# A change to a kernel

A Trainium2 kernel in raw Bass. Each change is traced through the code before it is run; then its result is given, and at the end why.

## The inputs

From the reference program:

~~~python
D_MODEL = 1024
BATCH = 1
SEQ = 256
DEPTH = 2
EPS = 1e-6
A_HEADS = 4
A_DK = 128
A_DV = 128
A_CONV = 4
A_CHUNK = 64
A_W = A_HEADS * A_DK
B_HEADS = 4
B_DK = 128
B_DV = 128
B_CHUNK = 64
B_W = B_HEADS * B_DK
C_PAIRS = ((128, 1), (512, 4), (2048, 16))
C_GROUPS = 3
C_HEADS = 4
C_DH = 128
C_BLOCK = 128
C_W = C_HEADS * C_DH
REL_BUCKETS = 32
REL_MAX_DIST = 2048
D_FF = 2816
N_EXPERTS = 8
TOP_K = 2
D_FF_EXPERT = 3584
IN_SPLITS = (3 * A_W, A_HEADS, A_HEADS, A_HEADS * A_DV,
             B_W, B_W, B_HEADS * B_DV, B_HEADS * B_DV,
             3 * C_GROUPS * C_W,
             3 * D_MODEL)
D_IN = 3 * A_W + 2 * A_HEADS + A_HEADS * A_DV + 2 * B_W + 2 * B_HEADS * B_DV + 3 * C_GROUPS * C_W + 3 * D_MODEL
kernel_name = "hybrid_deltanet_hgrn2_dilated_moe"
_drawn_inputs = setup_inputs
def setup_inputs(seed: int = 0) -> dict:
    key = jax.random.key(seed)
    ks = jax.random.split(key, 26)
    f32 = jnp.float32
    n_dense = (DEPTH + 1) // 2
    n_moe = DEPTH // 2
    def nrm(k, shape, fan_in):
        return jax.random.normal(k, shape, f32) * (fan_in ** -0.5)
    def gain(k, shape):
        return 1.0 + 0.02 * jax.random.normal(k, shape, f32)
    dt = jnp.exp(jax.random.uniform(ks[5], (DEPTH, A_HEADS), f32, math.log(0.001), math.log(0.1)))
    return {
        "x": jax.random.normal(ks[0], (BATCH, SEQ, D_MODEL), f32),
        "w_in": nrm(ks[1], (DEPTH, D_MODEL, D_IN), D_MODEL),
        "norm_mix": gain(ks[2], (DEPTH, D_MODEL)),
        "conv_a": nrm(ks[3], (DEPTH, A_CONV, 3 * A_W), A_CONV),
        "a_log": jnp.log(jax.random.uniform(ks[4], (DEPTH, A_HEADS), f32, 1.0, 16.0)),
        "dt_bias": dt + jnp.log(-jnp.expm1(-dt)),
        "gnorm_a": gain(ks[6], (DEPTH, A_DV)),
        "lb_logits": jax.random.normal(ks[7], (DEPTH, B_W), f32),
        "gnorm_b": gain(ks[8], (DEPTH, B_DV)),
        "qnorm_c": gain(ks[9], (DEPTH, C_GROUPS, C_DH)),
        "knorm_c": gain(ks[10], (DEPTH, C_GROUPS, C_DH)),
        "rel_bias": 0.2 * jax.random.normal(ks[11], (REL_BUCKETS, C_GROUPS * C_HEADS), f32),
        "w_br_a": nrm(ks[12], (DEPTH, A_HEADS * A_DV, D_MODEL), A_HEADS * A_DV),
        "w_br_b": nrm(ks[13], (DEPTH, B_HEADS * B_DV, D_MODEL), B_HEADS * B_DV),
        "w_br_c": nrm(ks[14], (DEPTH, C_W, D_MODEL), C_W),
        "w_out": nrm(ks[15], (DEPTH, D_MODEL, D_MODEL), D_MODEL),
        "norm_ffn": gain(ks[16], (DEPTH, D_MODEL)),
        "ffn_w1": nrm(ks[17], (n_dense, D_MODEL, D_FF), D_MODEL),
        "ffn_w3": nrm(ks[18], (n_dense, D_MODEL, D_FF), D_MODEL),
        "ffn_w2": nrm(ks[19], (n_dense, D_FF, D_MODEL), D_FF),
        "router": nrm(ks[20], (n_moe, D_MODEL, N_EXPERTS), D_MODEL),
        "moe_w1": nrm(ks[21], (n_moe, N_EXPERTS, D_MODEL, D_FF_EXPERT), D_MODEL),
        "moe_w3": nrm(ks[22], (n_moe, N_EXPERTS, D_MODEL, D_FF_EXPERT), D_MODEL),
        "moe_w2": nrm(ks[23], (n_moe, N_EXPERTS, D_FF_EXPERT, D_MODEL), D_FF_EXPERT),
    }
def setup_inputs(seed=0):
    import zlib
    import numpy as np
    out = dict(_drawn_inputs(seed))
    spreads = {}
    factors = {'gnorm_b': 3.368, 'qnorm_c': 8.0, 'knorm_c': 8.0, 'gnorm_a': 3.386, 'rel_bias': 3.654}
    for name, (base, spread) in spreads.items():
        noise = np.random.default_rng([zlib.crc32(name.encode()), seed]).standard_normal(out[name].shape)
        drawn = base * np.exp(spread * noise) if base else spread * noise
        out[name] = __import__('jax').numpy.asarray(drawn.astype(out[name].dtype))
    for name, factor in factors.items():
        out[name] = (out[name] * factor).astype(out[name].dtype)
    return out
~~~

## The kernel

This version passes the check below. Parts that the changes do not touch are left out, as marked.

~~~python
import math
from contextlib import ExitStack, contextmanager
import concourse.bass as bass
import numpy as np
from concourse import mybir
F32 = mybir.dt.float32
F32R = mybir.dt.float32r
I32 = mybir.dt.int32
U32 = mybir.dt.uint32
ALU = mybir.AluOpType
ACT = mybir.ActivationFunctionType
AX = mybir.AxisListType
P = 128
T = 256
TT = T // P
D = 1024
# ... lines 17 to 27 left out
E = 8
FF, FFE = 2816, 3584
SUB = 256
# ... lines 31 to 42 left out
U_GATES, U_C, U_BR, U_OUT, U_FF = 16, 28, 46, 52, 56
U_DENSE = 3 * (FF // SUB)
LAYER_U = (0, U_FF + U_DENSE)
U_END = LAYER_U[1] + U_FF
STEPS_DENSE = FF // SUB
SUBE = 512
STEPS_EXPERT = FFE // SUBE
UNITS_EXPERT = 6 * STEPS_EXPERT
N_ROW_LOADS = 7
EXPERT_R = STEPS_EXPERT
PAIRS = E // 2
SPREAD = E - 1
K_ID, K_LE, K_GT, K_M0, K_MT, K_N = 0, 1, 2, 3, 4, 11
LEVELS = 7
R_CONV, R_LB, R_GA, R_GB, R_QN, R_KN, R_FN, R_N = 0, 96, 104, 106, 108, 114, 120, 128
DIST = 384
def shape_constants():
# ... lines 60 to 64 left out
    masks = np.stack([t.astype(np.float32) for t in tiles], 1)
# ... lines 66 to 78 left out
    return masks, buckets
class Signal:
    def __init__(self, ctx, nc, name, per_layer=1, ahead=0):
        self.sem = ctx.enter_context(nc.semaphore(name))
# ... lines 83 to 85 left out
    def count(self, n):
        return n + self.ahead
class Program:
# ... lines 89 to 99 left out
    def loop(self, eng, trips, steps, rounds=1):
        with eng.Fori(0, trips) as i:
# ... lines 102 to 105 left out
            assert self.n - n == steps, f"{self.n - n} steps in a turn, not {steps}"
            assert self.u - u == 6 * rounds, f"{self.u - u} units in a turn"
            self.turn, self.rounds = turn, r
        self.n, self.u = n + trips * steps, u + trips * 6 * rounds
def build(ctx, nc, dram):
    cursor = nc.sbuf_base + (-nc.sbuf_base) % 128
    def sb(name, shape, dtype=F32, at=None):
        nonlocal cursor
        size = int(np.prod(shape[1:])) * 4
# ... lines 115 to 117 left out
        assert at + size <= nc.sbuf_usable_end, (name, at + size - nc.sbuf_usable_end)
        return nc.alloc_sbuf_tensor_at(name, shape, dtype, offset=at)
# ... lines 120 to 128 left out
    consts = sb("consts", [P, K_N, P])
# ... lines 130 to 142 left out
    ident, le, gt = consts[:, K_ID, :], consts[:, K_LE, :], consts[:, K_GT, :]
# ... lines 144 to 162 left out
    hn = sb("hn", [P, TT, D], at=c0)
# ... lines 164 to 184 left out
    rows = sb("rows", [P, P], at=u0)
# ... lines 186 to 212 left out
    PS = ctx.enter_context(nc.psum_tensor("PS", [P, 8, 512], F32))
# ... lines 214 to 221 left out
    unit_used = signal("unit_used")
    act_step = signal("act_step")
    dve_step = signal("dve_step")
    x_here = [signal(f"x_here{t}") for t in range(TT)]
    first_here = signal("first_here")
    masks_here = signal("masks_here")
    rows_here = signal("rows_here")
# ... lines 229 to 351 left out
    e_rows_here = signal("e_rows_here")
# ... lines 353 to 369 left out
    def wide(ap, n):
        return ap.unsqueeze(2).broadcast_to([P, ap.shape[1], n])
    def over(ap, m):
        return ap.unsqueeze(1).broadcast_to([P, m, ap.shape[1]])
    ones = ones_t[:, :]
# ... lines 375 to 377 left out
    def p_kept(lv, c):
        return c if lv == 1 else 4 * lv - 5 + 2 * c
    block = ctx.enter_context(nc.Block())
    @block.tensor
    def _(pe):
        prog = Program(None)
        for sig in (c_Td, e_done, pickT_done, f_gT):
            pe.sem_inc(sig.sem, sig.ahead)
        def products(out, a_hi, a_lo, b_hi, b_lo, first, last):
            pe.matmul(out, a_hi, b_hi, start=first, stop=False, skip_group_check=True)
            pe.matmul(out, a_hi, b_lo, start=False, stop=False, skip_group_check=True)
            return pe.matmul(out, a_lo, b_hi, start=False, stop=last, skip_group_check=True)
        def unit_ready(k=0):
            pe.wait_ge(hi_made.sem, prog.unit(1 + k))
            pe.wait_ge(lo_made.sem, prog.unit(1 + k))
            return hi[(prog.u + k) % SPLIT], lo[(prog.u + k) % RAW]
# ... lines 394 to 406 stand in the diff
                    turn(1, 2 * j)
                    turn(1, 2 * j + 1).then_inc(turned.sem, 1)
        def input_ready(L, idx, k):
            if k % 2 == 0:
                pe.wait_ge(actT_lo_made.sem, actT_lo_made.at(L, idx + k // 2))
        def group_T(pair, halves=(0, 1), hold=False, first_of=None):
            for half in halves:
                w_hi, w_lo = unit_ready()
                for ct in range(4):
                    if hold and ct == 2:
                        pe.wait_ge(params_kept.sem, 5)
                    out = PS[:, 2 * pair + ct // 2, (ct % 2) * T:(ct % 2 + 1) * T]
                    for k in range(4):
                        a = half * 4 + k
                        if first_of is not None and ct == 0:
                            input_ready(first_of, 0, k)
# ... lines 423 to 438 left out
        def group_part(pair, half, t):
            w_hi, w_lo = unit_ready()
            for k in range(4):
                a = half * 4 + k
                ins = products(PS[:, 2 * pair + t, :],
                               actT_hi[:, a, t * P:(t + 1) * P], actT_lo[:, a, t * P:(t + 1) * P],
                               unit_view(w_hi, 4)[:, k, :], unit_view(w_lo, 4)[:, k, :],
                               first=half == 0 and k == 0, last=half == 1 and k == 3)
            if t == TT - 1:
                unit_over(ins)
        def heads(fn):
            for h in range(H):
                ins = fn(h)
            return ins
        def mm(out, a, b, first=True, last=True):
# ... lines 454 to 463 stand in the diff
        def parameters():
            pe.wait_ge(table_here.sem, 33)
            for g in range(GROUPS):
                ins = pe.matmul(PS[0:H, 1 + g, 0:DIST], table[:, g * H:(g + 1) * H], picks[:, g, :],
                                start=True, stop=True)
# ... lines 469 to 476 stand in the diff
                               actT_hi[:, k, :], actT_lo[:, k, :], first=k == 0, last=k == KT - 1)
            ins.then_inc(n_done.sem, 1)
        def turn_narrow(b, w):
            pe.wait_ge(n_kept.sem, w + 1)
            for t in range(TT):
                ins = pe.transpose(PS[:, b, 8 * t:8 * t + 8], narrow[:, t * P:(t + 1) * P], ident[0:8, 0:8])
# ... lines 483 to 490 stand in the diff
            pe.wait_ge(actT_lo_made.sem, actT_lo_made.at(L, 3))
            pe.wait_ge(ab_split.sem, 2)
            narrow_product(7, L)
            group_T(0, (1,))
            if L == 0:
                pe.wait_ge(params_kept.sem, 5)
            turn_narrow(4, L).then_inc(ab_done.sem, 1)
            group_T(1)
            pe.wait_ge(a_raw.sem, a_raw.at(L, 5))
            group_T(0)
            pe.wait_ge(a_raw.sem, a_raw.at(L, 11))
            group_nat(1)
            pe.wait_ge(ab_read.sem, ab_read.at(L))
            if L == 0:
                pe.wait_ge(masks_here.sem, 16)
            pe.wait_ge(a_g.sem, a_g.at(L))
            mm(PS[:, 4, 0:H], gt, a_s[:, 8, 0:H])
            mm(PS[:, 4, H:2 * H], le, a_s[:, 8, H:2 * H]).then_inc(a_cum.sem, 1)
# ... lines 509 to 516 left out
        def deltanet(L):
# ... lines 518 to 529 left out
            for n, (made, c, src, b) in enumerate(((a_qn, 0, t_x, 4), (a_qn, 1, t_x, 7),
                                                   (a_kn, 0, k_nat, 5), (a_kn, 1, k_nat, 0))):
                pe.wait_ge(made.sem, made.at(L, c))
                heads(lambda h: pe.transpose(PS[:, b, hs(h)], src[:, c, h, :], ident)).then_inc(a_back.sem, 1)
            pe.wait_ge(a_v.sem, a_v.at(L, 1))
            for n, (b, lhs, rhs) in enumerate(((6, le, t_m), (1, le, t_m), (2, gt, t_n), (3, gt, t_n))):
# ... lines 536 to 538 left out
                mm(PS[:, b, :], lhs, rhs[:, n % 2].rearrange("p h j -> p (h j)")).then_inc(a_dec.sem, 1)
            qT, kT = a_act[:, 0:H, :], a_act[:, H:2 * H, :]
            pe.wait_ge(a_T.sem, a_T.at(L, 3))
            for n, (b, c, rhs) in enumerate(((4, 0, kT), (7, 1, kT), (5, 0, qT), (0, 1, qT))):
                heads(lambda h: mm(PS[:, b, hs(h)], kT[:, h, c * P:(c + 1) * P],
# ... lines 544 to 550 left out
            def off_by_x(lv, c):
                pe.wait_ge(a_No.sem, a_No.at(L, 2 * lv - 3 + c if lv > 1 else 0))
                pe.wait_ge(a_X.sem, a_X.at(L, 2 * lv - 3 + c if lv > 1 else 0))
                heads(lambda h: mm(PS[:, 4 + c, hs(h)], t_w[:, c, h, :], t_x[:, c, h, :])).then_inc(a_P.sem, 1)
# ... lines 555 to 557 left out
            for lv in range(1, LEVELS - 1):
                for c in range(TT):
                    pe.wait_ge(a_kept.sem, a_kept.at(L, p_kept(lv, c)))
                    heads(lambda h: mm(PS[:, 6 + c, hs(h)], t_y[:, c, h, :], t_m[:, c, h, :])).then_inc(a_XP.sem, 1)
# ... lines 562 to 565 left out
            for c in range(TT):
                pe.wait_ge(a_kept.sem, a_kept.at(L, p_kept(LEVELS - 1, c)))
                heads(lambda h: mm(PS[:, c, hs(h)], t_m[:, c, h, :], t_y[:, c, h, :])).then_inc(a_XT.sem, 1)
            pe.wait_ge(a_r0.sem, a_r0.at(L))
            pe.wait_ge(a_Y.sem, a_Y.at(L, 1))
            heads(lambda h: mm(PS[:, 4, hs(h)], t_y[:, 0, h, :], t_w[:, 0, h, :])).then_inc(a_vn.sem, 1)
            pe.wait_ge(a_vc.sem, a_vc.at(L, 0))
            pe.wait_ge(a_kg.sem, a_kg.at(L))
            heads(lambda h: mm(PS[:, 5, hs(h)], t_v[:, 0, h, :], t_x[:, 0, h, :])).then_inc(a_S.sem, 1)
            pe.wait_ge(a_attn.sem, a_attn.at(L, 1))
            pe.wait_ge(gate_tanh.sem, gate_tanh.at(L, 2))
            heads(lambda h: mm(PS[:, 2, hs(h)], attn[:, 0, h, :], t_x[:, 0, h, :])).then_inc(a_o.sem, 1)
            pe.wait_ge(a_Sc.sem, a_Sc.at(L))
            heads(lambda h: mm(PS[:, 6, hs(h)], kT[:, h, P:T], t_x[:, 1, h, :])).then_inc(a_kS.sem, 1)
            heads(lambda h: mm(PS[:, 7, hs(h)], qT[:, h, P:T], t_x[:, 1, h, :])).then_inc(a_qS.sem, 1)
# ... lines 581 to 583 left out
            heads(lambda h: mm(PS[:, 4, hs(h)], t_y[:, 1, h, :], t_w[:, 1, h, :])).then_inc(a_vn.sem, 1)
            pe.wait_ge(a_vc.sem, a_vc.at(L, 1))
            heads(lambda h: mm(PS[:, 3, hs(h)], attn[:, 1, h, :], t_m[:, 0, h, :])).then_inc(a_o.sem, 1)
# ... lines 587 to 590 left out
        def turn_output(L, br, src):
            pe.wait_ge(o_made.sem, o_made.at(L, br))
            for h in range(H):
                for t in range(TT):
                    a = src[:, t, h, :] if len(src.shape) == 4 else src[:, t, hs(h)]
# ... lines 596 to 599 left out
        def hgrn(L):
            units = iter([(g, half) for g in range(1, 6) for half in range(2)])
            for n in range(LEVELS + 2):
                pe.wait_ge(b_qk.sem, b_qk.at(L, n))
                if n == LEVELS + 1:
                    pe.wait_ge(g_tanh.sem, g_tanh.at(L, 4))
                    heads(lambda h: mm(PS[:, 0, hs(h)], b_ke[:, h, 0:P], b_qe[:, h, P:T])).then_inc(b_att.sem, 1)
                else:
# ... lines 608 to 611 left out
                    for c in range(TT):
                        for h in range(H):
                            t = slice(c * P, (c + 1) * P)
                            ins = mm(PS[:, pair + c, hs(h)], k[:, h, t], q[:, h, t])
                    ins.then_inc(b_att.sem, 1)
                for _ in range(1 if n else 2):
# ... lines 618 to 622 left out
            for h in range(H):
                mm(PS[:, 4, hs(h)], b_attn[:, 0, h, :], b_i[:, 0, hs(h)])
                mm(PS[:, 5, hs(h)], b_attn[:, 1, h, :], b_i[:, 1, hs(h)], last=False)
                ins = mm(PS[:, 5, hs(h)], b_attn[:, 2, h, :], b_i[:, 0, hs(h)], first=False)
            ins.then_inc(b_od.sem, 1)
        def dilated(L):
            pe.wait_ge(g_tanh.sem, g_tanh.at(L, 5))
            with prog.loop(pe, GROUPS, 0) as g:
                pe.wait_ge(c_nm.sem, c_nm.count(L * 6 + 2 * g))
                group_nat(0)
                group_nat(1)
                def turn_c(j):
                    pe.wait_ge(c_nm.sem, c_nm.count(L * 6 + 2 * g + j + 1))
                    pe.wait_ge(c_Te.sem, c_Te.count(L * 6 + 2 * g + j))
# ... lines 637 to 642 left out
                pe.wait_ge(c_vc.sem, c_vc.count(L * 3 + g))
# ... lines 644 to 648 left out
            def scores(n):
# ... lines 650 to 655 left out
                for g in range(GROUPS):
                    out = PS[:, g // 2, (g % 2) * T:(g % 2) * T + keys]
                    ins = mm(out, c_qT[:, g * H + h, t * P:(t + 1) * P], c_kT[:, g * H + h, 0:keys])
# ... lines 659 to 667 left out
            def values(n):
# ... lines 669 to 675 left out
                for m, (g, s) in enumerate(tiles(n)):
                    ins = mm(PS[:, 2 + n % 2, 0:P], c_pT[:, m * P:(m + 1) * P],
# ... lines 678 to 758 left out
        def route(t, half):
# ... lines 760 to 763 left out
            for k in range(4 * half, 4 * half + 4):
                ins = mm(PS[:, 2 * t, 0:E], xT[:, t, k, :], router_g[:, k, :], first=k == 0, last=k == KT - 1)
# ... lines 766 to 780 left out
        def dense():
            turn_input(fn, 1, 0, 4)
            def up(m, s, first=False):
                pe.wait_ge(f_gm.sem, f_gm.count(m - 1))
# ... lines 785 to 795 left out
            def down(m, s, first=False, last=False):
                pe.wait_ge(f_lo.sem, f_lo.count(m + 1))
# ... lines 798 to 820 left out
        def gather(n):
            pe.wait_ge(norm_made.sem, norm_made.at(1, 5))
            pe.wait_ge(pick_made.sem, 2 * n + 2)
            for k in range(KT):
                for t in range(TT):
                    ins = mm(PS[:, 6 + k // 4, (k % 4) * P:(k % 4 + 1) * P],
# ... lines 827 to 829 left out
        def find_rows(n):
            pe.wait_ge(pick_made.sem, 2 * n + 2)
            for t in range(TT):
                ins = mm(PS[:, 3, T:T + 1], pick[:, t, :], ids[:, t:t + 1], first=t == 0, last=t == TT - 1)
            ins.then_inc(row_done.sem, 1)
        def turn_rows(n):
            pe.wait_ge(e_rows_here.sem, 16 * n)
# ... lines 837 to 841 left out
        def scatter(n):
            pe.wait_ge(pickT_made.sem, n - SPREAD + 1)
            pe.wait_ge(y_lo_made.sem, y_lo_made.count(n - SPREAD + 1))
            for t in range(TT):
                for half in range(2):
                    for part, src in enumerate((y_hi, y_lo)):
                        ins = pe.matmul(PS[:, 4 + 2 * t + half, :], pickT[:, t, :],
                                        src[:, half * 512:(half + 1) * 512], start=part == 0, stop=part == 1)
                ins.then_inc(s_done.sem, 1)
        def scatter_last(n, turn):
            pe.wait_ge(pickT_made.sem, n - SPREAD + 1)
            for half in range(2):
                if half:
                    pe.wait_ge(y_lo_made.sem, y_lo_made.count(n - SPREAD + 1))
                else:
                    pe.wait_ge(y_lo_half.sem, turn + 1)
                for t in range(TT):
                    for part, src in enumerate((y_hi, y_lo)):
                        ins = pe.matmul(PS[:, 4 + 2 * t + half, :], pickT[:, t, :],
                                        src[:, half * 512:(half + 1) * 512], start=part == 0, stop=part == 1)
                    ins.then_inc((s_done if half else s_half).sem, 1)
        def expert(n, s, turn, first, last):
            base = STEPS_DENSE + STEPS_EXPERT * n
# ... lines 865 to 873 left out
            def turn_f(m):
                pe.wait_ge(f_gm.sem, f_gm.count(m + 1))
# ... lines 876 to 878 left out
            def down(m, first=False, last=False, parts=(0, 1), buf=0):
                pe.wait_ge(f_lo.sem, f_lo.count(m + 1))
# ... lines 881 to 898 left out
            pe.wait_ge(e_lo_made.sem, e_lo_made.count(2 * n + 2))
# ... lines 900 to 912 left out
            if turn and not first:
                pe.wait_ge(s_read.sem, s_read.count((n - SPREAD) * 2 - 1))
# ... lines 915 to 923 left out
            with prog.loop(pe, STEPS_EXPERT - 4, 0) as i:
                step(base + 3 + i)
            if not last:
                if turn and not first:
                    pe.wait_ge(s_read.sem, s_read.count((n - SPREAD) * 2))
# ... lines 929 to 932 left out
            m = base + STEPS_EXPERT - 1
# ... lines 934 to 942 left out
        def experts(turn):
            if turn:
                pe.wait_ge(s_read.sem, s_read.count(2))
# ... lines 946 to 957 left out
        def moe():
# ... lines 959 to 965 left out
            mm(PS[:, 1, 0:E], le, r_t[:, 12, 0:E])
            mm(PS[:, 1, E:2 * E], le, r_t[:, 12, E:2 * E], last=False)
            mm(PS[:, 1, E:2 * E], ones, r_t[:, 12, 0:E], first=False)
            mm(PS[:, 1, 2 * E:3 * E], ones, r_t[:, 12, 0:E], last=False)
            mm(PS[:, 1, 2 * E:3 * E], ones, r_t[:, 12, E:2 * E], first=False).then_inc(r_done.sem, 1)
# ... lines 971 to 979 left out
    def _(act):
# ... lines 981 to 984 left out
        def prep(count):
            for _ in range(count):
                slot = prog.u % RAW
                arrived = 16 * (prog.u // RAW + 1)
                act.wait_ge(raw_full[slot].sem, arrived if prog.rounds is None else arrived + prog.rounds * 16)
                if prog.u >= SPLIT:
                    act.wait_ge(unit_used.sem, prog.unit(1 - SPLIT))
                act.activation(hi[prog.u % SPLIT][:, :], raw[slot][:, :], COPY).then_inc(hi_made.sem, 1)
                prog.u += 1
        def used(L, n):
            act.wait_ge(unit_used.sem, LAYER_U[L] + n)
        def rsqrt_of(out, in_, scale, bias_out, sig):
            act.activation(out, in_, LN, bias=eps_t, scale=scale).then_inc(act_step.sem, 1)
            act.wait_ge(act_step.sem, prog.step())
            act.activation(out, out, EXP, bias=bias_out, scale=-0.5).then_inc(sig.sem, 1)
        def load_tables():
            act.preload_act_table_set(LN_EXP_SET)
        def norm_scale(L, phase, t):
# ... lines 1003 to 1009 stand in the diff
            act.wait_ge(act_step.sem, prog.step())
            act.activation(ln, ss, LN, bias=eps_t, scale=1.0 / D).then_inc(act_step.sem, 1)
            act.wait_ge(act_step.sem, prog.step())
            act.activation(r, ln, EXP, scale=-0.5).then_inc(norm_r.sem, 1)
        def load(dst, src, sig):
# ... lines 1015 to 1032 stand in the diff
            act.wait_ge(ab_here.sem, 48)
            act.activation(ab_hi[:, :, :, :], ab[:, 0:DEPTH, :, :], COPY).then_inc(ab_split.sem, 1)
        def parameters():
            act.wait_ge(params_done.sem, 3)
            act.activation(by_dist[:, :, :], PS[0:H, 1:1 + GROUPS, 0:DIST], COPY).then_inc(params_kept.sem, 1)
            for a, z, scale in ((R_CONV, R_LB, 0.5), (R_LB, R_GA, 1.0), (R_GA, R_QN, 0.5), (R_QN, R_N, 1.0)):
                act.activation(small[:, a:z], PS[:, 3, DIST + a:DIST + z], COPY, scale=scale).then_inc(params_kept.sem, 1)
            act.wait_ge(params_kept.sem, 5)
            act.wait_ge(par_here.sem, 32)
            act.activation(a_rate[:, :, :], a_par[:, 0, :, :], EXP).then_inc(lb_e.sem, 1)
        def turn_input(idx, L, b):
            for j in range(4):
                act.wait_ge(turned.sem, turned.at(L, idx + j))
                act.activation(actT_hi[:, 2 * j:2 * j + 2, :].rearrange("p a b -> p (a b)"),
                               PS[:, b + j, :], COPY).then_inc(actT_hi_made.sem, 1)
        def narrow_kept(b, w):
            act.wait_ge(n_done.sem, w + 1)
            act.activation(narrow[:, :], PS[0:8, b, 0:T], COPY).then_inc(n_kept.sem, 1)
        def mixer(L):
            if L:
                prep(2)
                load_tables()
# ... lines 1055 to 1057 left out
            turn_input(0, L, 0 if L else 4)
# ... lines 1059 to 1066 left out
            def conv_in(g):
# ... lines 1068 to 1070 left out
                for b in range(2):
# ... lines 1072 to 1074 left out
                    for n in range(2):
                        col = R_CONV + (L * TAPS + TAPS - 1) * CT + ct + n
# ... lines 1077 to 1113 left out
            load_tables()
# ... lines 1115 to 1117 left out
        def flat(t):
            return t[:, :, :, :].rearrange("p a b c -> p (a b c)") if len(t.shape) == 4 else \
# ... lines 1120 to 1182 left out
        def output_norm(L, br, src, tmp, made):
            load_tables()
            act.wait_ge(made.sem, made.at(L, made.per_layer - 1))
            act.activation(flat(tmp), flat(src), SQ).then_inc(o_sq.sem, 1)
# ... lines 1187 to 1190 left out
        def turn_output(L, br):
            act.wait_ge(o_T.sem, o_T.at(L, 2 * br + 1))
            col = (R_GA, R_GB)[br] + L
# ... lines 1194 to 1224 left out
        def dilated(L):
            act.wait_ge(o_made.sem, o_made.at(L, 1))
            with prog.loop(act, GROUPS, 2) as g:
                u = LAYER_U[L] + U_C + 6 * g
                def square(j):
                    act.wait_ge(unit_used.sem, u + 2 * j + 2)
                    act.wait_ge(c_ss.sem, c_ss.count(L * 6 + 2 * g + j))
                    act.activation(flat(c_sq), bank(2 * j, 2 * j + 1), SQ).then_inc(c_sqd.sem, 1)
                    act.wait_ge(c_ss.sem, c_ss.count(L * 6 + 2 * g + j + 1))
                    rsqrt_of(stat[:, 8:16], stat[:, 0:8], 1.0 / P, zero_t, c_r)
                def turned_c(j):
                    act.wait_ge(c_Td.sem, c_Td.count(L * 6 + 2 * g + j + 1))
                    dst = (c_qT, c_kT)[j]
                    col = (R_QN, R_KN)[j] + L * GROUPS
                    out, src = dst[:, bass.ds(g * H, H), :].rearrange("p a b -> p (a b)"), bank(4, 5)
                    if j == 0:
                        out, src = (ap.rearrange("p (n i) -> p n i", i=P) for ap in (out, src))
                        src = src[:, :, ::-1]
                    act.activation(out, src, COPY, scale=small[:, bass.ds(g + col, 1)]).then_inc(c_Te.sem, 1)
# ... lines 1244 to 1249 left out
                act.wait_ge(unit_used.sem, u + 6)
# ... lines 1251 to 1295 left out
        def dense():
            load_tables()
# ... lines 1298 to 1301 left out
            turn_input(8, 0, 4)
            U = LAYER_U[0] + U_FF
            def half_step(m, s, used, preps=(1, 2)):
                act.wait_ge(unit_used.sem, used)
                act.wait_ge(f_gm.sem, f_gm.count(m - 1))
# ... lines 1307 to 1309 left out
                act.wait_ge(f_gm.sem, f_gm.count(m + 1))
# ... lines 1311 to 1321 left out
        def tokens(n, s):
            for j in range(2):
                act.wait_ge(e_done.sem, e_done.count(2 * n + j + 1))
                act.activation(e_hi[s][:, 4 * j:4 * j + 4, :].rearrange("p a b -> p (a b)"), bank(6 + j),
                               COPY).then_inc(e_hi_made.sem, 1)
        def results(used):
            act.wait_ge(unit_used.sem, used)
            act.activation(y_hi[:, :], bank(4, 5), COPY).then_inc(y_hi_made.sem, 1)
        def results_out(n, used):
            act.wait_ge(unit_used.sem, used)
            act.wait_ge(fn_out.sem, n * 16 + 32)
            act.activation(y_out[:, :], bank(4, 5), COPY).then_inc(y_hi_made.sem, 1)
        def results_last(turn, used):
            act.wait_ge(y_half.sem, turn + 1)
            act.activation(y_hi[:, 0:512], bank(4), COPY).then_inc(y_hi_half.sem, 1)
            act.wait_ge(unit_used.sem, used)
            act.activation(y_hi[:, 512:D], bank(5), COPY).then_inc(y_hi_made.sem, 1)
        def expert(n, s, turn, U, first, last):
            base = STEPS_DENSE + STEPS_EXPERT * n
            def silu(m, used):
                act.wait_ge(unit_used.sem, used)
                act.wait_ge(f_gm.sem, f_gm.count(m))
                act.activation(f_s[0][:, :], PS[:, 0, :], SILU).then_inc(f_silu.sem, 1)
            def high(m, buf=0):
                act.wait_ge(f_gT.sem, f_gT.count(m - STEPS_DENSE + 1))
# ... lines 1347 to 1360 left out
            if turn or last:
                act.wait_ge(pickT_done.sem, pickT_done.count(n - SPREAD + 1))
# ... lines 1363 to 1366 left out
            with prog.loop(act, STEPS_EXPERT - 3, 0) as i:
# ... lines 1368 to 1374 left out
            m = STEPS_EXPERT - 1
            prep(1)
            silu(base + m, U + 6 * m)
            if last:
# ... lines 1379 to 1381 left out
                results_last(turn, U + UNITS_EXPERT)
# ... lines 1383 to 1386 left out
        def experts(turn):
            U = U_END + E * UNITS_EXPERT * turn
# ... lines 1389 to 1391 left out
            with prog.loop(act, PAIRS - 1, 0, rounds=2 * EXPERT_R) as i:
                for s in (1, 0):
                    expert(i * 2 + (n + 2 - s), s, turn, i * (2 * UNITS_EXPERT) + (U + (2 - s) * UNITS_EXPERT), False, False)
            expert(n + E - 1, 1, turn, U + (E - 1) * UNITS_EXPERT, False, True)
        def moe():
            load_tables()
# ... lines 1398 to 1418 left out
    def _(dve):
# ... lines 1420 to 1422 left out
        def prep(count):
            for _ in range(count):
# ... lines 1425 to 1429 left out
        def used(L, n):
            dve.wait_ge(unit_used.sem, LAYER_U[L] + n)
        def flat(t):
            return t[:, :, :, :].rearrange("p a b c -> p (a b c)") if len(t.shape) == 4 else \
                t[:, :, :].rearrange("p a b -> p (a b)")
        def flat8(t):
            return t[:, :, :, :].rearrange("p a b c -> p (a b) c") if len(t.shape) == 4 else \
# ... lines 1437 to 1449 left out
        def norm(L, phase, t):
            src = x
            dst, g = fn if phase else hn, f_gain[:, :]
            if L == 0 and phase == 0:
                g = PS[:, 0:2, :].rearrange("p a b -> p (a b)")
            dve.wait_ge(norm_r.sem, norm_r.at(L, 2 * phase + t))
            dve.wait_ge(*((gain_here.sem, 16 * (2 * L + phase)) if L or phase else (params_done.sem, 1)))
            for c in ((slice(0, D),), (slice(0, D // 2), slice(D // 2, D)))[t]:
                dve.scalar_tensor_tensor(dst[:, t, c], src[:, t, c], stat[:, 4 + t:5 + t], g[:, c],
# ... lines 1459 to 1464 left out
        lbr = small[:, R_LB:R_LB + 2 * H].rearrange("p (l h) -> p l h", l=2)
        def parameters():
            dve.wait_ge(params_kept.sem, 5)
            dve.wait_ge(ab_here.sem, 48)
            tt(router_g[:, :, :], ab[:, 2, :, :], wide(small[:, R_FN:R_FN + KT], E), ALU.mult).then_inc(router_made.sem, 1)
# ... lines 1470 to 1488 left out
        def turn_input(idx, L, b):
            for j in range(4):
                dve.wait_ge(actT_hi_made.sem, actT_hi_made.at(L, idx + j))
                v = slice(2 * j, 2 * j + 2)
                tt(actT_lo[:, v, :].rearrange("p a b -> p (a b)"), bank(b + j),
                   actT_hi[:, v, :].rearrange("p a b -> p (a b)").bitcast(F32),
                   ALU.subtract).then_inc(actT_lo_made.sem, 1)
        def mixer(L):
# ... lines 1497 to 1501 left out
            turn_input(0, L, 0 if L else 4)
# ... lines 1503 to 1513 left out
            def conv(g):
# ... lines 1515 to 1517 left out
                for tap in range(TAPS - 1):
                    for n in range(H):
                        ct = g * H + n
                        col = R_CONV + (L * TAPS + tap) * CT + ct
                        src, w = a_in[:, ct, tap:tap + T], small[:, col:col + 1]
                        ins = dve.scalar_tensor_tensor(a_act[:, ct, :], src, w, a_act[:, ct, :],
# ... lines 1524 to 1606 left out
        def deltanet(L):
            beta, g, r_q, r_k = (a_s[:, n, :] for n in (0, 8, 15, 16))
            for n, (src, k) in enumerate(((t_w, 0), (t_v, 1))):
                dve.wait_ge(a_sq.sem, a_sq.at(L, 2 + k))
                ins = dve.tensor_reduce(a_s[:, 9 + n, :], flat8(src), AX.X, ALU.add)
# ... lines 1612 to 1641 left out
            tt(flat8(t_x), flat8(t_m), over(consts[:, K_M0, :], 8), ALU.mult).then_inc(dve_step.sem, 1)
# ... lines 1643 to 1645 left out
            def off(lv, c):
                tt(t_w[:, c], t_n[:, c], over(consts[:, K_MT + lv, :], H), ALU.mult).then_inc(a_No.sem, 1)
            dve.wait_ge(a_Nc.sem, a_Nc.at(L, 1))
            tt(flat8(t_w), flat8(t_n), over(consts[:, K_MT + 1, :], 8), ALU.mult).then_inc(a_No.sem, 1)
            tt(flat8(t_y), flat8(t_n), over(consts[:, K_MT, :], 8), ALU.mult).then_inc(dve_step.sem, 1)
# ... lines 1651 to 1697 left out
        def output_norm(L, br, src, sq, gate):
# ... lines 1699 to 1701 left out
            tt(flat8(src), flat8(src), wide(a_s[:, 19, :], P), ALU.mult).then_inc(dve_step.sem, 1)
            dve.wait_ge(dve_step.sem, prog.step())
            if br:
                dve.wait_ge(gate_tanh.sem, gate_tanh.at(L, 2))
                by_sigmoid(flat8(src), flat8(gate), flat8(src)).then_inc(o_made.sem, 1)
            else:
                tt(flat8(src), flat8(src), flat8(gate), ALU.mult).then_inc(o_made.sem, 1)
            dve.wait_ge(o_made.sem, o_made.at(L, br))
        def hgrn(L):
# ... lines 1711 to 1723 left out
            def masked(n):
# ... lines 1725 to 1730 left out
                mask = ident if n == 0 else consts[:, K_MT + n - 1, :]
# ... lines 1732 to 1760 left out
        def dilated(L):
            with prog.loop(dve, GROUPS, 0) as g:
                def normed(j):
# ... lines 1764 to 1766 left out
                    dve.wait_ge(c_Td.sem, c_Td.count(L * 6 + 2 * g + j))
# ... lines 1768 to 1853 left out
        def split_output(L, br):
            col = (R_GA, R_GB)[br] + L
# ... lines 1856 to 1868 left out
        def dense():
            turn_input(8, 0, 4)
            prep(2)
            def half_step(m, s, preps=(1, 2)):
                dve.wait_ge(f_silu.sem, m + 1)
                dve.wait_ge(f_lo.sem, f_lo.count(m - 1))
# ... lines 1875 to 1879 left out
                dve.wait_ge(f_gm.sem, f_gm.count(m + 1))
# ... lines 1881 to 1889 left out
            for t in range(TT):
                dve.wait_ge(*((unit_used.sem, LAYER_U[1]) if t else (x_sum.sem, x_sum.at(0, 2))))
                tt(x[:, t, :], x[:, t, :], bank(4 + 2 * t, 5 + 2 * t), ALU.add).then_inc(x_made.sem, 1)
                dve.wait_ge(x_made.sem, x_made.at(0, 4 + t))
        def choose(n, e, turn):
            dve.wait_ge(e_done.sem, e_done.count(2 * n))
            if turn:
                dve.wait_ge(pickT_done.sem, pickT_done.count(n - SPREAD))
# ... lines 1898 to 1910 left out
        def add_to_x(n, e, t):
            dve.wait_ge(s_done.sem, (n - SPREAD) * 2 + t + 1)
# ... lines 1913 to 1915 left out
        def add_last(n, e, turn):
            for half in range(2):
                h = slice(half * 512, (half + 1) * 512)
                for t in range(TT):
                    if half:
                        dve.wait_ge(s_done.sem, (n - SPREAD) * 2 + t + 1)
                    else:
                        dve.wait_ge(s_half.sem, 2 * turn + t + 1)
                    col = slice(e + t * E, e + t * E + 1)
                    dve.scalar_tensor_tensor(x[:, t, h], bank(4 + 2 * t + half), r_t[:, 15, col], x[:, t, h],
                                             ALU.mult, ALU.add).then_inc((s_read if half else x_half).sem, 1)
        def places():
            dve.wait_ge(slots_here.sem, 6)
            pos, base, val, part = (r_t[:, n, :] for n in (14, 16, 17, 18))
            tt(val, pos, base, ALU.add).then_inc(dve_step.sem, 1)
            dve.wait_ge(dve_step.sem, prog.step())
            dve.scalar_tensor_tensor(val, pos, float(P), val, ALU.is_lt, ALU.mult).then_inc(dve_step.sem, 1)
            dve.wait_ge(dve_step.sem, prog.step())
            for k in range(2):
                tt(part, r_t[:, 4 + k, :], val, ALU.mult).then_inc(dve_step.sem, 1)
                dve.wait_ge(dve_step.sem, prog.step())
                dve.tensor_reduce(r_t[:, 19, k * TT:(k + 1) * TT], part.rearrange("p (t e) -> p t e", t=TT),
                                  AX.X, ALU.add).then_inc(dve_step.sem, 1)
# ... lines 1939 to 1946 stand in the diff
            dve.wait_ge(dve_step.sem, prog.step())
        def results_last(n, turn):
            dve.wait_ge(y_hi_half.sem, turn + 1)
            tt(y_lo[:, 0:512], bank(4), y_hi[:, 0:512].bitcast(F32), ALU.subtract).then_inc(y_lo_half.sem, 1)
            dve.wait_ge(y_hi_made.sem, n + 1)
            tt(y_lo[:, 512:D], bank(5), y_hi[:, 512:D].bitcast(F32), ALU.subtract).then_inc(y_lo_made.sem, 1)
        def results(n):
            dve.wait_ge(y_hi_made.sem, n + 1)
            tt(y_lo[:, :], bank(4, 5), y_hi[:, :].bitcast(F32), ALU.subtract).then_inc(y_lo_made.sem, 1)
        def expert(n, e, s, turn, U, first, last):
            base = STEPS_DENSE + STEPS_EXPERT * n
            def multiply(m, used):
                dve.wait_ge(unit_used.sem, used)
                dve.wait_ge(f_silu.sem, m + 1)
                dve.wait_ge(f_gT.sem, f_gT.count(m - STEPS_DENSE))
# ... lines 1962 to 1992 left out
            if last and turn == 0:
                for i in range(STEPS_EXPERT - 4):
# ... lines 1995 to 2000 left out
            else:
                with prog.loop(dve, STEPS_EXPERT - 4, 0) as i:
# ... lines 2003 to 2009 left out
            m = STEPS_EXPERT - 1
            prep(3)
            multiply(base + m, U + 6 * m + 2)
            if last:
# ... lines 2014 to 2016 left out
                if turn == 0:
                    add_back(STEPS_EXPERT - 4)
# ... lines 2019 to 2023 left out
        def experts(turn):
# ... lines 2025 to 2027 left out
            U = U_END + E * UNITS_EXPERT * turn
# ... lines 2029 to 2032 left out
            with prog.loop(dve, PAIRS - 1, 0, rounds=2 * EXPERT_R) as i:
                for s in (1, 0):
                    expert(i * 2 + (n + 2 - s), i * 2 + (2 - s), s, turn,
                           i * (2 * UNITS_EXPERT) + (U + (2 - s) * UNITS_EXPERT), False, False)
            expert(n + E - 1, E - 1, 1, turn, U + (E - 1) * UNITS_EXPERT, False, True)
            add_last(n + E - 1, E - 1, turn)
        def moe():
# ... lines 2040 to 2091 left out
            tt(r8(6), r8(4), wide(r_t[:, 11, 0:2], E), ALU.mult).then_inc(dve_step.sem, 1)
            dve.wait_ge(dve_step.sem, prog.step())
            tt(r8(7), r8(5), wide(r_t[:, 11, 2:4], E), ALU.mult).then_inc(dve_step.sem, 1)
            dve.wait_ge(dve_step.sem, prog.step())
            tt(r16(15), r16(6), r16(7), ALU.add).then_inc(dve_step.sem, 1)
            dve.wait_ge(dve_step.sem, prog.step())
            prep(1)
            experts(0)
            more = second_turn(dve, prog)
            with dve.If(more > 0):
                prep(3)
                dve.wait_ge(s_read.sem, s_read.count(2))
                experts(1)
        mixer(0)
        dense()
        mixer(1)
# ... lines 2108 to 2113 stand in the diff
        pool.wait_ge(hankel_moved.sem, 16)
        pool.dma_start(bias[:, :, :], bass.AP(hankel_dram.tensor, 0, [[1, P], [DIST, GROUPS * H], [1, T]]))\
            .then_inc(hankel_moved.sem, 16)
        for L in range(DEPTH):
            if L:
                pool.wait_ge(norm_made.sem, norm_made.at(L - 1, 5))
                pool.dma_start(f_gain[:, :], dram["norm_mix"][L:L + 1, :].partition_broadcast(P)
                               .rearrange("q o d -> q (o d)")).then_inc(gain_here.sem, 16)
            pool.wait_ge(o_lo_made.sem, o_lo_made.at(L, 3))
            if L:
                pool.wait_ge(gain_here.sem, 16 * 2 * L)
            pool.dma_start(f_gain[:, :], dram["norm_ffn"][L:L + 1, :].partition_broadcast(P)
                           .rearrange("q o d -> q (o d)")).then_inc(gain_here.sem, 16)
        pool.wait_ge(x_made.sem, x_made.at(1, 3))
        pool.iota(slots_i[:, :], pattern=[[1, 2 * P]], base=0, channel_multiplier=0).then_inc(slots_here.sem, 1)
        pool.wait_ge(slots_here.sem, 1)
# ... lines 2130 to 2135 left out
        pool.iota(slots_i[:, 0:TT * E], pattern=[[0, TT], [P, E]], base=-SPREAD * P, channel_multiplier=0)\
            .then_inc(slots_here.sem, 1)
        pool.wait_ge(slots_here.sem, 5)
        pool.tensor_copy(r_t[:, 16, :], slots_i[:, 0:TT * E]).then_inc(slots_here.sem, 1)
        pool.memset(y_out[:, :], 0.0).then_inc(slots_here.sem, 1)
        pool.wait_ge(norm_made.sem, norm_made.at(1, 5))
        pool.dma_start(fn_dram.rearrange("(t p) d -> p t d", p=P), fn[:, :, :]).then_inc(fn_out.sem, 16)
        pool.wait_ge(fn_out.sem, 16)
        pool.wait_ge(slots_here.sem, 7)
        pool.dma_start(y_dram[SPREAD * P:E * P, :], y_out[:, :]).then_inc(fn_out.sem, 16)
        for n in range(1, E):
            pool.wait_ge(row_made.sem, n + 1)
            if n > 1:
                pool.wait_ge(e_done.sem, e_done.count(2 * n))
            pool.indirect_dma_start(e_rows[:, :], None, fn_dram[:, :],
                                    bass.IndirectOffsetOnAxis(ap=row_i[:, 0:1], axis=0)).then_inc(e_rows_here.sem, 16)
            pool.wait_ge(y_hi_made.sem, n)
# ... lines 2153 to 2158 stand in the diff
    def _(sp):
        prog = Program(None)
        def load(dst, src, sig):
            sp.dma_start(dst, src).then_inc(sig.sem, 16)
        def unit(src, k):
            slot = prog.u % RAW
            if prog.u >= RAW:
                sp.wait_ge(unit_used.sem, prog.unit(1 - RAW))
            load(unit_view(raw[slot], k), src, raw_full[slot])
            prog.u += 1
        def rows_of(ap):
            return ap.rearrange("(k p) n -> p k n", p=P)
        def cols(L, c):
            for half in range(2):
                sl = bass.ds(c, 512) if not isinstance(c, int) else slice(c, c + 512)
# ... lines 2174 to 2182 stand in the diff
        load(ab[:, 2, :, :], rows_of(dram["router"][0]), ab_here)
        for n, name in enumerate(("a_log", "dt_bias")):
            load(a_par[:, n, :, :], dram[name].rearrange("(o l) h -> o l h", o=1).partition_broadcast(P)
                 .rearrange("q o l h -> q (o l) h"), par_here)
        load(consts[:, K_ID + 1:K_N, :], dram["masks"][:, K_ID + 1:K_N, :], masks_here)
        def mixer(L):
            for g in range(0 if L else 1, 3):
                cols(L, C_QKV + g * W)
            cols(L, C_AGATE)
            for g in range(4):
                cols(L, C_BQ + g * W)
            with prog.loop(sp, 2, 0) as i:
                for k in range(3):
                    cols(L, i * (3 * 512) + (C_BR + k * 512))
            with prog.loop(sp, GROUPS, 0) as g:
                for j in range(3):
                    cols(L, g * W + (C_CQKV + j * GROUPS * W))
            for k in range(6):
                half = slice(k % 2 * 512, (k % 2 + 1) * 512)
                unit(rows_of(dram["w_br"][k // 2, L, :, half]), 4)
            for half in range(2):
                for k in range(2):
                    unit(rows_of(dram["w_out"][L, k * 512:(k + 1) * 512, half * 512:(half + 1) * 512]), 4)
# ... lines 2206 to 2209 left out
        def dense():
            w1, w3, w2 = (dram[n][0] for n in ("ffn_w1", "ffn_w3", "ffn_w2"))
            def down(c):
                rows = bass.ds(c, SUB) if not isinstance(c, int) else slice(c, c + SUB)
                unit(rows_of(w2[rows, :]), 2)
# ... lines 2215 to 2224 left out
        def experts():
            def of(e):
                return bass.ds(e, 1) if not isinstance(e, int) else slice(e, e + 1)
            def up(e, c):
                for name in ("moe_w1", "moe_w3"):
                    w = dram[name][0, of(e), :, :].rearrange("o r n -> (o r) n")
# ... lines 2231 to 2233 left out
            def down(e, c):
                for part in range(2):
                    at = c + part * SUB
                    rows = bass.ds(at, SUB) if not isinstance(at, int) else slice(at, at + SUB)
                    unit(rows_of(dram["moe_w2"][0, of(e), rows, :].rearrange("o r n -> (o r) n")), 2)
            def steps(e):
                with prog.loop(sp, STEPS_EXPERT - 1, 0) as c:
# ... lines 2241 to 2243 left out
            with prog.loop(sp, E - 1, 0, rounds=EXPERT_R) as e:
                steps(e)
                up(e + 1, 0)
                down(e, (STEPS_EXPERT - 1) * SUBE)
            steps(E - 1)
            down(E - 1, (STEPS_EXPERT - 1) * SUBE)
# ... lines 2250 to 2252 left out
        out = dram["out"][0].rearrange("(t p) d -> p t d", p=P)
        def store(turn):
            sp.wait_ge(x_half.sem, 2 * (turn + 1))
            load(out[:, :, 0:512], x[:, :, 0:512], out_here)
            sp.wait_ge(s_read.sem, s_read.count(2 + 2 * E * turn))
            load(out[:, :, 512:D], x[:, :, 512:D], out_here)
# ... lines 2259 to 2265 left out
_NAMES = ["x", "w_in", "norm_mix", "conv_a", "a_log", "dt_bias", "gnorm_a", "lb_logits", "gnorm_b", "qnorm_c",
          "knorm_c", "rel_bias", "w_out", "norm_ffn", "ffn_w1", "ffn_w3", "ffn_w2", "router", "moe_w1",
          "moe_w3", "moe_w2"]
def kernel(**inputs):
# ... lines 2270 to 2272 left out
    masks, buckets = shape_constants()
    given = {name: np.ascontiguousarray(inputs[name]) for name in _NAMES}
    given["w_br"] = np.stack([np.asarray(inputs[n]) for n in ("w_br_a", "w_br_b", "w_br_c")])
    given["masks"], given["buckets"] = masks, buckets
    dram, arrays = {}, {}
    for name, a in given.items():
        arrays[f"in_{name}"] = a
        dram[name] = nc.dram_tensor(f"in_{name}", a.shape, mybir.dt.from_np(a.dtype), kind="ExternalInput").ap()
    dram["out"] = nc.dram_tensor("out_x", (1, T, D), F32, kind="ExternalOutput").ap()
    with ExitStack() as ctx:
        build(ctx, nc, dram)
    return _run(nc, [arrays], core_ids=[0]).results[0]["out_x"]
~~~

## The check

Each version is built for the chip and then run in the instruction-level simulator with its race detector on. The run must end, and the outputs must be finite and agree with the reference within bounds. A version can fail by a data race, a semaphore race, a deadlock, NaN or inf, wrong values, a read of memory that it has not written, or a refusal by the build. The simulator fills memory that was never written with NaN and refuses most reads of bytes that still belong to an earlier tile.

## Change 1, to the kernel above

~~~diff
--- before.py
+++ after.py
@@ -394,13 +394,14 @@
         def unit_over(ins):
             ins.then_inc(unit_used.sem, 1)
             prog.u += 1
-        def turn_input(tile, phase, L, b):
+        def turn_input(tile, phase, L, b, fill=0):
             def turn(t, k):
                 return pe.transpose(PS[:, b + k // 2, (2 * (k % 2) + t) * P:(2 * (k % 2) + t + 1) * P],
                                     tile[:, t, k * P:(k + 1) * P], ident)
             pe.wait_ge(norm_made.sem, norm_made.at(L, 3 * phase))
             for k in range(KT):
                 turn(0, k)
+            ones_pass(fill)
             for half in range(2):
                 pe.wait_ge(norm_made.sem, norm_made.at(L, 3 * phase + 1 + half))
                 for j in range(2 * half, 2 * half + 2):
@@ -454,10 +455,12 @@
             return pe.matmul(out, a, b, start=first, stop=last)
         def hs(h):
             return slice(h * P, (h + 1) * P)
+        def ones_pass(count):
+            for _ in range(count):
+                mm(PS[:, 3, 0:P], ones, ones)
         pe.wait_ge(tiny_made.sem, 5)
-        for _ in range(22):
-            mm(PS[:, 7, 0:P], ones, ones)
-        pe.wait_ge(first_here.sem, 32)
+        ones_pass(4)
+        pe.wait_ge(first_here.sem, 16)
         for half in range(2):
             ins = mm(PS[:, half, :], ones_t[0:1, :], gain[0:1, half * 512:(half + 1) * 512])
         ins.then_inc(params_done.sem, 1)
@@ -469,8 +472,6 @@
             ins.then_inc(params_done.sem, 1)
             pe.wait_ge(rows_here.sem, 16 * N_ROW_LOADS)
             pe.transpose(PS[:, 3, DIST:DIST + R_N], rows[0:R_N, :], ident[0:R_N, 0:R_N]).then_inc(params_done.sem, 1)
-            for _ in range(8):
-                mm(PS[:, 0, 0:P], ones, ones)
         def narrow_product(b, w):
             for k in range(KT):
                 ins = products(PS[0:8, b, 0:T], ab_hi[:, w, k, :], ab_lo[:, w, k, :],
@@ -483,8 +484,9 @@
             return ins
         def mixer(L):
             if L == 0:
-                pe.wait_ge(first_here.sem, 32)
-            turn_input(hn, 0, L, 0 if L else 4)
+                pe.wait_ge(x_here[1].sem, 32)
+                ones_pass(4)
+            turn_input(hn, 0, L, 0 if L else 4, fill=0 if L else 2)
             if L == 0:
                 parameters()
             group_T(0, (0,), hold=L == 0, first_of=L)
@@ -1003,7 +1005,7 @@
             if L or phase:
                 act.wait_ge(x_made.sem, x_made.at(L, 2 + t) if phase else x_made.at(L - 1, 4 + t))
             else:
-                act.wait_ge(x_here[t].sem, 16)
+                act.wait_ge(x_here[t].sem, 32 if t else 16)
             dst = fn if phase else hn
             ss, ln, r = (stat[:, n + t:n + t + 1] for n in (0, 2, 4))
             act.activation(dst[:, t, :], x[:, t, :], SQ, accum_out=ss).then_inc(act_step.sem, 1)
@@ -1015,18 +1017,8 @@
             act.dma_start(dst, src).then_inc(sig.sem, 16)
         load(picks[:, :, :], dram["buckets"], table_here)
         load(table[0:BUCKETS, :], dram["rel_bias"], table_here)
-        rows_of_small = (
-            (R_CONV, dram["conv_a"].rearrange("l t (c p) -> (l t c) p", p=P)),
-            (R_LB, dram["lb_logits"].rearrange("l (h p) -> (l h) p", p=P)),
-            (R_GA, dram["gnorm_a"]), (R_GB, dram["gnorm_b"]),
-            (R_QN, dram["qnorm_c"].rearrange("l g p -> (l g) p")),
-            (R_KN, dram["knorm_c"].rearrange("l g p -> (l g) p")),
-            (R_FN, dram["norm_ffn"][1:2, :].rearrange("l (k p) -> (l k) p", p=P)))
-        assert len(rows_of_small) == N_ROW_LOADS
-        for r, src in rows_of_small:
-            load(rows[r:r + src.shape[0], :], src, rows_here)
+        load_tables()
         act.wait_ge(tiny_made.sem, 4)
-        load_tables()
         for t in range(TT):
             norm_scale(0, 0, t)
         def split_narrow():
@@ -1939,8 +1931,7 @@
                 dve.wait_ge(dve_step.sem, prog.step())
             dve.tensor_scalar(y_at[:, :], r_t[:, 19, 0:2 * TT], float(SPREAD * P), None, ALU.add).then_inc(row_made.sem, 1)
         def add_back(c):
-            if c == 0:
-                dve.wait_ge(e_rows_here.sem, 16 * (SPREAD + 2 * TT))
+            dve.wait_ge(e_rows_here.sem, 16 * (SPREAD + c + 1))
             t = c % TT
             dve.scalar_tensor_tensor(x[:, t, :], y_back[:, c, :], r_t[:, 11, c:c + 1], x[:, t, :],
                                      ALU.mult, ALU.add).then_inc(dve_step.sem, 1)
@@ -2108,6 +2099,16 @@
         moe()
     @block.gpsimd
     def _(pool):
+        rows_of_small = (
+            (R_CONV, dram["conv_a"].rearrange("l t (c p) -> (l t c) p", p=P)),
+            (R_LB, dram["lb_logits"].rearrange("l (h p) -> (l h) p", p=P)),
+            (R_GA, dram["gnorm_a"]), (R_GB, dram["gnorm_b"]),
+            (R_QN, dram["qnorm_c"].rearrange("l g p -> (l g) p")),
+            (R_KN, dram["knorm_c"].rearrange("l g p -> (l g) p")),
+            (R_FN, dram["norm_ffn"][1:2, :].rearrange("l (k p) -> (l k) p", p=P)))
+        assert len(rows_of_small) == N_ROW_LOADS
+        for r, src in rows_of_small:
+            pool.dma_start(rows[r:r + src.shape[0], :], src).then_inc(rows_here.sem, 16)
         pool.wait_ge(params_kept.sem, 1)
         pool.dma_start(hankel_dram.rearrange("(g h) z -> h g z", g=GROUPS), by_dist[:, :, :])\
             .then_inc(hankel_moved.sem, 16)
@@ -2153,6 +2154,8 @@
             pool.dma_start(y_dram[(n - 1) * P:n * P, :], y_out[:, :]).then_inc(fn_out.sem, 16)
         pool.wait_ge(fn_out.sem, 32 + 16 * SPREAD)
         for c in range(2 * TT):
+            pool.wait_ge(unit_used.sem, U_END + (E - 1) * UNITS_EXPERT + 8 + 6 * c)
+            pool.wait_ge(e_rows_here.sem, 16 * (SPREAD + c))
             pool.indirect_dma_start(y_back[:, c, :], None, y_dram[:, :],
                                     bass.IndirectOffsetOnAxis(ap=y_at[:, c:c + 1], axis=0)).then_inc(e_rows_here.sem, 16)
     @block.sync
@@ -2174,9 +2177,9 @@
                 unit(rows_of(dram["w_in"][L, half * 512:(half + 1) * 512, sl]), 4)
         xr = dram["x"][0].rearrange("(t p) d -> t p d", p=P)
         load(gain[0:1, :], dram["norm_mix"][0:1, :], first_here)
-        load(consts[:, K_ID, :], dram["masks"][:, K_ID, :], first_here)
-        for t in range(TT):
-            load(x[:, t, :], xr[t], x_here[t])
+        load(x[:, 0, :], xr[0], x_here[0])
+        load(consts[:, K_ID, :], dram["masks"][:, K_ID, :], x_here[1])
+        load(x[:, 1, :], xr[1], x_here[1])
         cols(0, C_QKV)
         for n in range(DEPTH):
             load(ab[:, n, :, :], rows_of(dram["w_in"][n, :, C_AB:C_AB + 2 * H]), ab_here)
~~~

### Trace

1. Hunks in order.
 - PE `turn_input` gains `fill=0`; `ones_pass(fill)` runs between the t=0 and t=1 transposes.
 - `ones_pass` writes `PS[:, 3, 0:P]`. The 22 opening passes into bank 7 become 4 into bank 3, and the `first_here` wait falls from 32 to 16.
 - `parameters` loses eight bank-0 passes.
 - PE `mixer(0)` waits `x_here[1]` at 32, makes 4 passes, and uses `fill=2`.
 - ACT `norm_scale` waits 32 for t=1.
 - ACT drops seven `rows` loads and moves `load_tables()` ahead of the `tiny_made` wait.
 - DVE `add_back(c)` waits `16 * (SPREAD + c + 1)` at every c.
 - Pool issues the seven `rows` loads, and each final gather gets two waits.
 - SP moves the identity load onto `x_here[1]`.

2. Names. `ones_pass` and `mm` are defined after `turn_input` in the same PE function, but `turn_input` is called only from `mixer` and `dense`, later. `rows`, `P`, `N_ROW_LOADS`, `U_END`, `E` and `UNITS_EXPERT` are all visible to the Pool function. `dense` calls `turn_input(fn, 1, 0, 4)` with the default fill of 0, so no pass lands there. `mixer(1)` also gets 0.

3. Bank 3. Does any other engine touch it while a pass writes? Passes run at the start (4), at the head of `mixer(0)` (4), and between transposes (2). PE transposes of that call use b=4, thus banks 4 to 7. DVE `norm` reads `PS[:, 0:2, :]`, banks 0 and 1. ACT first reads bank 3 in `parameters`, behind `act.wait_ge(params_done.sem, 3)`, and the third increment comes from the `rows` transpose after every pass. PE then writes `PS[0:H, 1 + g, 0:DIST]` with start=True; for g=2 that is bank 3, columns 0 to 383. The Trainium skill's PSUM page says matmuls land in issue order and that a `first_mm` write overwrites, so the pass values do not leak into it. The transpose writes columns 384 to 511, which no pass touches.

4. Removed bank-0 passes. They carried no wait or increment. The next writer of bank 0 is `group_T(0, (0,), hold=True)`, which writes its first tile with its own start flag. Its predecessors, the DVE gain reads, precede `norm_made`, on which `turn_input` waits. Nothing is lost.

5. Gain. PE waits `first_here` at 16. The only printed increment left on it is the load of `gain[0:1, :]`, 16 in all. The matmuls into banks 0 and 1 read only `ones_t` and `gain`, so the identity is not needed there. Both printed waits for 32 are gone; the other lines using `first_here`, if any, are left out.

6. Identity and x. `x_here[1]` now gets two DMAs: `consts[:, K_ID, :]` and `x[:, 1, :]`, reaching 32. Can a waiter pass on partial completions? PE waits 32 and ACT waits `32 if t else 16`; 32 is the total of both, so neither transfer can be outstanding. `x_here[0]` still has one DMA and a wait of 16. The first use of `ident` on PE is the t=0 transpose, in program order behind the wait for 32. DVE `norm` reads x behind `norm_r`, which ACT raises after its x wait; for t=1 this also covers `consts[:, K_ID, :]`, which DVE uses much later as a mask. No cycle arises: these loads wait on nothing printed.

7. Rows. Destinations: 0 to 95 (2·4·12 rows of `conv_a`), 96 to 103, 104 to 105, 106 to 107, 108 to 113, 114 to 119, 120 to 127. All 128 rows are filled. Each DMA adds 16 to `rows_here`, 112 in total, equal to `16 * N_ROW_LOADS`, on which PE waits before transposing. Seven in flight on one semaphore are safe because the only printed wait is for the total. They are plain float32 loads, legal from the Pool queue. Does the move drop an order? The ACT loads stood before any ACT wait, so no earlier write was ordered before them; writers that reuse `u0` later must follow PE's transpose, and that transpose still follows the full count. The remainder of the `u0` layout is left out.
 Pool's next line waits `params_kept` at 1, which needs `params_done` at 3, which needs `rows_here`. Pool issued the loads ahead of that wait, so the chain runs forward.

8. ACT opening. `load_tables()` reads no SBUF tensor in its printed body; `eps_t` is read by the LN in `norm_scale`, which stays after `act.wait_ge(tiny_made.sem, 4)`. That closes the reorder.

9. Final gathers, counts. SPREAD = 7. The seven expert gathers leave `e_rows_here` at 112.
 - c=0: Pool waits 112, then the gather takes it to 128. DVE `add_back(0)` waits 16·8 = 128.
 - c=1: Pool waits 128, result 144, DVE waits 144.
 - c=3: Pool waits 160, result 176, DVE waits 176.
 Could gather c=1 supply part of 128? It is not issued until 128 has been reached, so each DVE wait identifies its own slice `y_back[:, c, :]`. The Pool self-wait is what makes the per-slice wait valid. PE's `16 * n` in `turn_rows` concerns earlier counts, each up to 96 reached before its successor is issued because of the `e_done` wait between; Pool's own wait for 112 holds back the successor of the last.

10. Final gathers, deadlock. U_FF = 56 and U_DENSE = 33, so U_END = 145; UNITS_EXPERT = 42. The last expert starts at unit 145 + 294 = 439. Pool thresholds are 447, 453, 459 and 465; the expert ends at 481, so all are reachable. Does DVE block inside `add_back(c)` before PE can use those units? Trips are `range(3)` and c=3 comes after `multiply(base + 6, U + 38)`, which needs 477, above 465. For trips 0 to 2 the exact body is left out, but PE's loop is `step(base + 3 + i)`, and three steps precede it on seven steps in total. If DVE has at least passed `multiply` for step 2+i, it has seen U+14+6i, above U+8+6i. The thresholds 8+6c advance by one step per trip and trail the multiplies by a step or more, so no circular wait shows.

11. Gather ordering otherwise. `fn_out` at 32 + 112 = 144 still precedes the first gather, so all `y_dram` rows are written. `y_at` is written by DVE before its `row_made` increment; the moved gathers only start later than before. `add_back` at c=3 waits for the last slice, so DVE still cannot leave the expert with a gather outstanding. Whether another engine reuses `y_back` bytes between the first and last gather cannot be seen.

12. Weighing. No printed line yields a fault. The riskiest new access is the per-slice read of `y_back[:, c, :]`; it is closed by `pool.wait_ge(e_rows_here.sem, 16 * (SPREAD + c))`, which keeps one gather in flight. Next is `ident` on a shared semaphore, closed by the wait for 32. What remains is unseen users of `first_here` or `x_here[1]`, and the left-out DVE trip. The forecast is that the version passes.

Verdict before the run: it passes the check (chance of passing: 85 in 100).

### Result

The version passed the check. It also gave the right result on a Trainium2 chip.

## Why change 1 passed

A near version failed with a data race:

~~~text
RaceCondition: Single-core race (core 0)
READ(y_back_158) without proper synchronization with prior op WRITE(y_back_158) that updates e_rows_here to 128, but this READ only waited on e_rows_here >= 112. The prior op is SDMA packets on SWDGE queue 0 (qPoolDynamic) engines 0,1,2,3,4,5,6,7,8,9,10,11,12,13,14,15 (#28 on engine 0).
Prior Instruction I-17149 :  PL DMACopy out=[dt.float32@y_back_158_set:[[4096, 128], [1, 1024]]] in=[dt.float32@y_dram_set:[[1024, 1024], [1, 1024]], dt.uint32@y_at_159_set:[[4, 128], [1, 1]], R[Pool_last_index_17147]] queue=qPoolDynamic mode=Copy oob_is_err=True cce_op=AluOpType.bypass single_packet=False ant_dge_precooked=False  update:S[e_rows_here]+=16
[cut]
~~~

From that version to this one:

~~~diff
--- before.py
+++ after.py
@@ -1932,6 +1932,5 @@
             dve.tensor_scalar(y_at[:, :], r_t[:, 19, 0:2 * TT], float(SPREAD * P), None, ALU.add).then_inc(row_made.sem, 1)
         def add_back(c):
-            if c == STEPS_EXPERT - 4 - 1:
-                dve.wait_ge(e_rows_here.sem, 16 * (SPREAD + 2 * TT))
+            dve.wait_ge(e_rows_here.sem, 16 * (SPREAD + c + 1))
             t = c % TT
             dve.scalar_tensor_tensor(x[:, t, :], y_back[:, c, :], r_t[:, 11, c:c + 1], x[:, t, :],
@@ -2157,4 +2156,5 @@
         for c in range(2 * TT):
             pool.wait_ge(unit_used.sem, U_END + (E - 1) * UNITS_EXPERT + 8 + 6 * c)
+            pool.wait_ge(e_rows_here.sem, 16 * (SPREAD + c))
             pool.indirect_dma_start(y_back[:, c, :], None, y_dram[:, :],
                                     bass.IndirectOffsetOnAxis(ap=y_at[:, c:c + 1], axis=0)).then_inc(e_rows_here.sem, 16)
~~~

The place most likely to break is the last expert's `add_back`. The kernel before the change waited at `c == 0` for `16 * (SPREAD + 2 * TT)` = 176, which is all four gathers. The change spreads the gathers over the expert's steps, so each read of `y_back[:, c, :]` needs, at or before it, a wait that covers its own gather.

The line that keeps it right is `dve.wait_ge(e_rows_here.sem, 16 * (SPREAD + c + 1))`: 128, 144, 160 and 176.

The near version waited only under `if c == STEPS_EXPERT - 4 - 1`, which is c = 2, so the reads for c = 0 and c = 1 had no wait. Its message names a gather into `y_back` that takes `e_rows_here` to 128, and a READ known to have waited only for 112, the total after the seven expert gathers. The READ is likely `add_back(0)`.

The second added line, `pool.wait_ge(e_rows_here.sem, 16 * (SPREAD + c))`, makes each count mean one slice. The Trainium skill's DMA page says that two DMAs in flight on one semaphore can fill a count before the first has landed. A version without only that line is not run. The rule comes from the message and that page.

The trace in hindsight. The forecast was right. Step 9 decided it: with SPREAD = 7 the gathers reach 128, 144, 160 and 176, and each DVE wait equals the count of its own slice. 

Step 10's numbers also hold: U_END 145, last expert from 439, thresholds 447 to 465, and 477 for the last `multiply`. Its account of trips 0 to 2 rested on left-out lines, as did step 9's remark on `turn_rows` and step 11's on reuse of `y_back`. The pass settles for the simulator run the doubts about unseen users of `first_here` and `x_here[1]`, and the circular wait. The chip gave the right result too.

To carry over. When one wait for a group of DMAs is split so that slices are consumed as they arrive, check that every read waits for the count of its own slice, and that the next DMA on that semaphore is not issued before that count is reached.
